# A change to a kernel

A Trainium2 kernel in Tile. Each change is traced through the code before it is run; then its result is given, and at the end why.

## The inputs

From the reference program:

~~~python
D_MODEL = 1024
BATCH = 1
SEQ = 1024
DEPTH = 1
DEC_BATCH = 8
DEC_SEQ = 4
PAST_LEN = 8192
PAGE_SIZE = 128
A_WIDTH = D_MODEL // 2
A_HEAD_DIM = 64
A_HEADS = A_WIDTH // A_HEAD_DIM
A_DECAY_LORA = 64
A_AAA_LORA = 64
A_MV_LORA = 32
A_GATE_LORA = 128
GN_EPS_A = 64e-5
B_WIDTH = D_MODEL - A_WIDTH
B_HEADS = 4
B_DV = B_WIDTH // B_HEADS
B_DK = B_DV // 2
B_KW = B_HEADS * B_DK
B_GATE_LORA = 16
GLA_LOGIT_NORM = 16.0
GLA_CHUNK = 64
RMS_EPS = 1e-5
D_FF = 2816
CONV_W = 3
ALPHA = (2 * DEPTH) ** 0.25
BETA = (8 * DEPTH) ** -0.25
LN_EPS = 1e-5
SHIFT_W = 3 * A_WIDTH + A_DECAY_LORA + A_AAA_LORA + A_GATE_LORA
GLA_IN_W = 2 * B_KW + 2 * B_WIDTH + B_GATE_LORA
IN_W = SHIFT_W + GLA_IN_W
kernel_name = 'hybrid_rwkv7_gla_convglu_step'
_first_inputs = setup_inputs
_narrow_inputs = setup_inputs
~~~

The reference program's inputs, by name, type and shape:

~~~text
x_prompt: float32 [1, 1024, 1024]
x_sample: float32 [8, 4, 1024]
state_rwkv: float32 [1, 8, 8, 64, 64]
state_shift: float32 [1, 8, 1, 1792]
state_gla: float32 [1, 8, 4, 64, 128]
state_conv: float32 [1, 8, 2, 2816]
w_in: float32 [1, 1024, 3344]
tok_mu: float32 [1, 1792]
w0: float32 [1, 512]
w_lora_up: float32 [1, 64, 512]
a0: float32 [1, 512]
a_lora_up: float32 [1, 64, 512]
g_lora_up: float32 [1, 128, 512]
k_k: float32 [1, 512]
k_a: float32 [1, 512]
r_k: float32 [1, 8, 64]
lnx_g: float32 [1, 512]
lnx_b: float32 [1, 512]
vres_bias: float32 [0, 512]
vres_down: float32 [0, 512, 32]
vres_up: float32 [0, 32, 512]
gla_f_up: float32 [1, 16, 256]
gla_f_bias: float32 [1, 256]
gla_norm_g: float32 [1, 128]
w_out: float32 [1, 1024, 1024]
ln1_g: float32 [1, 1024]
ln1_b: float32 [1, 1024]
w_up: float32 [1, 1024, 5632]
conv_w: float32 [1, 3, 2816]
conv_b: float32 [1, 2816]
w_down: float32 [1, 2816, 1024]
ln2_g: float32 [1, 1024]
ln2_b: float32 [1, 1024]
~~~

## The kernel

This version passes the check below. Parts that the changes do not touch are left out, as marked.

~~~python
import math
from contextlib import ExitStack
import concourse.bass as bass
import concourse.tile as tile
from concourse import mybir
from concourse.masks import make_identity
from concourse._compat import with_exitstack
F32 = mybir.dt.float32
F32R = mybir.dt.float32r
I32 = mybir.dt.int32
AF = mybir.ActivationFunctionType
ALU = mybir.AluOpType
AX = mybir.AxisListType
PSUM = bass.MemoryType.PSUM
P = 128
# ... lines 16 to 18 left out
NB = 8
NS = 4
NSAM = NB * NS
NT = NP + NSAM
# ... lines 23 to 44 left out
):
# ... lines 46 to 48 left out
        t, mode = 0.0, (P, P)
# ... lines 50 to 57 left out
        def matmul(self, out, lhsT, rhs, **kw):
            self.count(lhsT.shape[0], math.prod(lhsT.shape[1:]), math.prod(rhs.shape[1:]),
                       2 if rhs.dtype == F32 else 1)
            return nc.tensor.matmul(out, lhsT, rhs, **kw)
# ... lines 62 to 65 left out
    cp = ctx.enter_context(tc.tile_pool(name="cp", bufs=1))
    right = ExitStack()
    p1 = right.enter_context(tc.tile_pool(name="p1", bufs=1, side="right"))
# ... lines 69 to 74 left out
    ident = cp.tile([P, P], F32, name="ident")
    make_identity(nc, ident)
    mask = p1.tile([P, P], F32, name="mask")
    rep32 = p1.tile([P, 68 + NB], F32, name="rep32")
    smask, seqp, mhalf, mrow = rep32[:, 0:64], rep32[:, 64:72], rep32[:, 72:74], rep32[:, 74:76]
    seqf = p1.tile([P, NB, NB, NS], F32, name="seqf")
# ... lines 81 to 92 left out
    hwa = p1.tile([P, 8], F32, name="hwa")
    hng = p1.tile([P, 1], F32, name="hng")
    sst = p1.tile([P, NSHIFT, NB], F32, name="sst")
# ... lines 96 to 104 left out
    obs = cp.tile([P, KT, NSAM], F32, name="obs")
    sbon = p1.tile([P, 4, NSAM], F32, name="sbon")
    cx = ExitStack()
    psx = ExitStack()
    p2 = cx.enter_context(tc.tile_pool(name="p2", bufs=1))
# ... lines 110 to 112 left out
    pr = psx.enter_context(tc.tile_pool(name="pr", bufs=1, space=PSUM))
# ... lines 114 to 116 left out
    class Thread:
        def __init__(self, gen):
            self.gen, self.due, self.blocked, self.alive, self.free, self.prio = gen, 0.0, None, True, True, 0.0
# ... lines 120 to 126 left out
        def step(self):
# ... lines 128 to 130 left out
            item = next(self.gen, None)
            self.free, self.pe = False, True
            if item is None:
                self.alive, self.free = False, True
            elif not isinstance(item, tuple):
                self.due = pe.t + item
            elif item[0] == "off":
                self.due, self.pe = pe.t + item[1], False
            elif item[0] == "done":
                events.add(item[1])
            elif item[0] in ("wait", "until"):
                self.blocked = item[1]
                self.free = True
            elif item[0] == "free":
                events.discard(item[1])
            elif item[0] == "prio":
                self.prio = item[1]
# ... lines 148 to 174 left out
    def s1(shape, name, i):
        return rr_.tile(shape, F32, name=name, tag=f"s{i}")
# ... lines 177 to 180 left out
    def win_tile(c0, m=P, raws=(None, None)):
        out = []
        for raw, k0 in zip(raws, (0, 4)):
# ... lines 184 to 190 left out
    def gemm(ps, ws, s, e, m=P):
# ... lines 192 to 202 left out
    def otile(tag="o"):
        return po.tile([P, 512], F32, name="ops" + tag, tag=tag)
    def ttile():
        return pt.tile([P, 512], F32, name="t", tag="t")
    def s3(ap):
        return ap.rearrange("p (b t) -> p b t", t=NS)
    def c3(ap):
        return ap[:, 0:512].rearrange("p (c t) -> p c t", t=CH)
    def rsqrt_ln(out, src, bias, scale):
        act.activation(out, src, AF.Ln, bias=bias, scale=scale)
        act.activation(out, out, AF.Exp, scale=-0.5)
    def rows_rsqrt(cols, n, v0, v1, op0, op1):
        ps = ttile()
        for j in range((n + P - 1) // P):
# ... lines 217 to 223 stand in the diff
            pool.memset(a[:, 8:10], 1.0)
            dve.tensor_scalar(a[0:32, 8:10], ps[0:32, 8:10], v0, v1, op0, op1)
        dve.tensor_scalar(a[:, 0:8], ps[:, 0:8], v0, v1, op0, op1)
        dve.tensor_scalar(y.bitcast(I32), a.bitcast(I32), -0.5, 1597463007.0, ALU.mult, ALU.add)
        for _ in range(3):
            dve.scalar_tensor_tensor(t, a, -0.5, y, ALU.mult, ALU.mult)
            dve.tensor_tensor(t, t, y, ALU.mult)
            dve.scalar_tensor_tensor(y, t, 1.5, y, ALU.add, ALU.mult)
        return y
    def pair_rsqrt(sq, n, *ops):
        y = rows_rsqrt([(sq, sel2, 0)], n, *ops)
        act.copy(sq[:, 0:512].rearrange("p (a c) -> p a c", c=64), y[:, 0:8].unsqueeze(2).to_broadcast([P, 8, 64]))
        return y
    def pair_spread(ye):
        ps = ttile()
        for j in range(4):
            pe.transpose(ps[:, j * P:(j + 1) * P], ye[:, j * P:(j + 1) * P], ident)
# ... lines 241 to 244 left out
    def rwkv_inverse(Q):
# ... lines 246 to 265 left out
        for t in range(1, 16):
            dve.tensor_tensor(tm[:, 0:t, 0:t], tt[:, 0:t, 0:t],
                              la[:, t:t + 1, 0:t].to_broadcast([P, t, t]), ALU.mult)
# ... lines 269 to 290 left out
        ps = ttile()
        for c in range(8):
            for h in range(2):
                for q in range(2):
                    r0 = 64 - 64 * h + 32 * q
                    r = slice(r0, r0 + 32)
                    pe.matmul(ps[r, 32 * c:32 * c + 32], E[r, c, 0, 1 - h, 32 * q:32 * q + 32],
                              t16[r, c, :], start=True, stop=True, tile_position=(r0, r0))
# ... lines 299 to 301 left out
        ps = ttile()
        pv = ps[:, 0:256].rearrange("p (c j t) -> p c j t", c=8, j=2)
        for c in range(8):
            for h in range(2):
                r0 = 64 - 64 * h
                r = slice(r0, r0 + 32)
                pe.matmul(pv[r, c, 1, :], x32[r, c, :], yb[r, c, 0:16],
                          start=True, stop=True, tile_position=(r0, r0))
                for q in range(2):
                    r0 = 64 - 64 * h + 32 * q
                    r = slice(r0, r0 + 32)
                    pe.matmul(pv[r, c, 0, :], yb[r, c, :], x32[r, c, 16:32],
                              start=True, stop=True, tile_position=(r0, r0))
# ... lines 315 to 323 left out
        ps = ttile()
        for c in range(8):
            for h in range(2):
                a_, b_ = 64 - 64 * h, 96 - 64 * h
                pe.matmul(ps[b_:b_ + 32, 32 * c:32 * c + 32], E[a_:a_ + 32, c, 0, 1 - h, 32:64],
                          t32[a_:a_ + 32, c, :], start=True, stop=True, tile_position=(a_, b_))
# ... lines 330 to 334 left out
        ps = ttile()
        for c in range(8):
            for h in range(2):
                a_, b_ = 64 * h, 64 * h + 32
                pe.matmul(ps[a_:a_ + 32, 32 * c:32 * c + 32], yb[b_:b_ + 32, c, :],
                          x32[b_:b_ + 32, c, :], start=True, stop=True, tile_position=(b_, a_))
# ... lines 341 to 346 left out
    def rwkv_values(Q):
# ... lines 348 to 350 left out
        ps, pv = ttile(), ttile()
        for c in range(8):
            for h in range(2):
                pe.matmul(ps[oth[h], c * CH:(c + 1) * CH], E[own[h], c, 0, 1 - h, :], UV[own[h], c, own[h]],
                          start=True, stop=True, tile_position=(64 * h, 64 - 64 * h))
        for c in range(8):
            for h in range(2):
                pe.matmul(pv[own[h], c * CH:(c + 1) * CH], bkT[own[h], c, own[h]], UV[own[h], c, own[h]],
                          start=True, stop=True, tile_position=(64 * h, 64 * h))
        act.copy(Q.RU, ps.rearrange("p (c v) -> p c v", c=8))
        dve.tensor_tensor(Q.YS, pv.rearrange("p (c v) -> p c v", c=8),
                          Q.pcs.unsqueeze(2).to_broadcast([P, 8, 64]), ALU.mult)
# ... lines 363 to 365 left out
    def rwkv_chunks(Q):
        E, UV, bkT, ar, pcs, RU, YS = Q.E, Q.UV, Q.bkT, Q.ar, Q.pcs, Q.RU, Q.YS
        osb = Q.osb = p1.tile([P, 512], F32, name="osb", tag="gosb")
# ... lines 369 to 375 left out
        for c in range(8):
            S = Ss[c]
            pS = rr_.tile([P, 64], F32, name="pS", tag="pS")
            pool.tensor_tensor(pS, S, pcs[:, c:c + 1].to_broadcast([P, 64]), ALU.mult)
            pool.tensor_tensor(pS, pS, YS[:, c, :], ALU.add)
            rp = pr.tile([P, 512], F32, name="rp", tag="r")
            pe.matmul(rp[:, 0:64], az[c // 2 % 2][:, c % 2, :], S, start=True, stop=True)
# ... lines 383 to 385 left out
            dve.tensor_tensor(Rt, rp[:, 0:64], RU[:, c, :], ALU.add)
            yield ("off", L1)
            up = pr.tile([P, 512], F32, name="up", tag="r")
# ... lines 389 to 398 left out
        ops = otile()
        for c in range(8):
            for h in range(2):
                pe.matmul(ops[own[h], c * CH:(c + 1) * CH], Ss[c][own[h], :], ar[own[h], c, 1, :],
                          start=c == 0, stop=False, tile_position=(64 * h, 64 * h), skip_group_check=True)
        for c in range(8):
            for h in range(2):
                pe.matmul(ops[own[h], c * CH:(c + 1) * CH], UV[:, c, own[h]], E[:, c, 1, 1 - h, :],
                          start=False, stop=c == 7, tile_position=(0, 64 * h), skip_group_check=True)
        act.copy(osb, ops)
        pool.tensor_copy(srw[Q.p], Ss[8])
        yield L2
    def rwkv_tail(Q):
        p, on = Q.p, Q.osb
        sq = p1.tile([P, 512], F32, name="sqo", tag="sqo")
        yield 1.0
        oc = ttile()
        pe.matmul(oc, cmat, on, start=True, stop=True)
        act.activation(sq, oc, AF.Square)
        act.copy(on, oc)
        yield 1.5
        pair_rsqrt(sq, 512, 1.0 / 64, GN_EPS, ALU.mult, ALU.add)
        yield 4.0
        rs = pair_spread(sq)
        dve.scalar_tensor_tensor(on, on, col(V_LG + p), rs, ALU.mult, ALU.mult)
        dve.scalar_tensor_tensor(on, on, col(V_LB + p), Q.bon, ALU.add, ALU.add)
        yield 1.5
        gp_ = ttile()
        pe.matmul(gp_, gw[:, p * P:p * P + P], Q.H.gx[:, 0:512], start=True, stop=True)
        dve.tensor_tensor(on, on, gp_, ALU.mult)
        sp.dma_start(od[Q.i // 4][:, p, :], on)
        yield 1.0
    def rwkv_samples(g):
# ... lines 432 to 438 stand in the diff
        Us = [us[:, 0], us[:, 1]]
        for a in range(2):
            for h in range(2):
                for j in range(2):
                    sp.dma_start(nat[a][64 * j:64 * j + 64, :, 64 * h:64 * h + 64],
                                 state_rwkv[0, j::2, 4 * g + 2 * a + h].rearrange("b v k -> v b k"))
        yield 4.0
        for a in range(2):
            ps = ttile()
# ... lines 448 to 455 stand in the diff
            for h in range(2):
                r = slice(64 * h, 64 * h + 64)
                pe.matmul(ps[r, 64 * a:64 * a + 64], sbk[r, p].rearrange("p a b -> p (a b)"),
                          sar[r, p].rearrange("p a b -> p (a b)"), start=True, stop=True,
                          tile_position=(64 * h, 64 * h))
        dve.tensor_tensor(Es, ps[:, 0:128].rearrange("p (a t) -> p a t", a=2),
                          smask.unsqueeze(1).to_broadcast([P, 2, 64]), ALU.mult)
        yield 1.0
        ps = ttile()
        for a in range(2):
            p = 2 * g + a
            pe.transpose(ps[0:32, a * P:(a + 1) * P], sv[:, p, :], ident)
            pe.transpose(ps[0:64, (2 + a) * P:(3 + a) * P], sbk[:, p].rearrange("p a b -> p (a b)"), ident)
        psv = ps.rearrange("p (i a c) -> p i a c", i=2, a=2)
        for h in range(2):
            hs = slice(64 * h, 64 * h + 64)
# ... lines 472 to 492 stand in the diff
            up = pr.tile([P, 512], F32, name="up", tag="r")
            upv = up[:, 0:128].rearrange("p (a v) -> p a v", a=2)
            nx = suv if it == 2 else Us[it]
            for h in range(2):
                o = slice(64 * h, 64 * h + 32)
                for a in range(2):
                    pe.matmul(up[o, 64 * a:64 * a + 64], Es[o, a, 0:32], cur[o, a, :], start=True, stop=True,
                              tile_position=(64 * h, 64 * h))
# ... lines 501 to 519 stand in the diff
        yield 1.0
        oc = ttile()
        pe.matmul(oc[:, 0:64], cmat, osb, start=True, stop=True)
        act.activation(sq, oc[:, 0:64], AF.Square)
        act.copy(osb, oc[:, 0:64])
        for a in range(2):
            p = 2 * g + a
            sps = pss.tile([P, 512], F32, name="sps", tag="s")
            for h in range(2):
                r = slice(64 * h, 64 * h + 64)
                pe.matmul(sps[r, :], sbt[r, a, :], ue[r, a].rearrange("p a b -> p (a b)"), start=True, stop=True,
                          tile_position=(64 * h, 64 * h))
            dve.tensor_tensor(s0t[:, a], s0t[:, a], sps.rearrange("p (b v) -> p b v", b=NB), ALU.add)
            pool.tensor_tensor(s0t[:, a], s0t[:, a], spc[:, p, :].unsqueeze(2).to_broadcast([P, NB, 64]), ALU.mult)
        yield 1.0
        vp = ttile()
        pe.matmul(vp[:, 0:64], ones2, sq, start=True, stop=True)
        rsqrt_ln(sq, vp[:, 0:64], e_gn, 1.0 / 64)
        dve.tensor_tensor(on, osb, sq, ALU.mult)
        gp_ = ttile()
        for a in range(2):
            p = 2 * g + a
            onp = on[:, 32 * a:32 * a + 32]
            act.activation(onp, onp, AF.Identity, scale=col(V_LG + p), bias=col(V_LB + p))
# ... lines 544 to 548 left out
        for a in range(2):
            p = 2 * g + a
            ps = ttile()
            for b in range(4):
                pe.transpose(ps[:, b * P:(b + 1) * P],
                             s0t[:, a, 2 * b:2 * b + 2, :].rearrange("p a b -> p (a b)"), ident)
# ... lines 555 to 559 left out
    def gla_chain(gp, hf, st):
        qa, ep, kT, S, n, blocks = st["qa"], st["ep"], st["kT"], st["S"], st["n"], st["blocks"]
        osb = [pl.tile([P, 544], F32, name="gosb", tag="gos2", bufs=2) for h in range(2)]
        for c in range(8):
            if c % 4 == 0:
                ops = otile("og")
            pS = pl.tile([P, P], F32, name="gpS", tag="gpS", bufs=2)
            sps = pss.tile([P, 512], F32, name="gsps", tag="s")
            for h in range(2):
# ... lines 569 to 571 left out
                dve.tensor_scalar_mul(pS[own, :], S[h][own, c, :], pcv)
                pe.matmul(sps[own, 0:P], kT[oth, c, :], S[h][oth, c, :], start=True, stop=True,
                          tile_position=(64 - 64 * h, 64 * h))
                dst = S[h][own, c + 1, :] if c < 7 else sgl[gp][own, :]
                dve.scalar_tensor_tensor(dst, sps[own, 0:P], pcv, pS[own, :], ALU.mult, ALU.add)
            for h in range(2):
                o = 256 * h + c % 4 * CH
                pe.matmul(ops[:, o:o + CH], S[h][:, c, :], qa[h][:, c * CH:(c + 1) * CH],
                          start=True, stop=True)
            if c % 4 == 3:
                for h in range(2):
                    act.copy(osb[h][:, CH * (c - 3):CH * (c + 1)], ops[:, 256 * h:256 * h + 256])
            yield GY
        if n > 512:
            yield from gla_samples(gp, st, osb)
        sqs = [pl.tile([P, 544], F32, name="gsq", tag=f"qa{h}") for h in range(2)]
        for h in range(2):
            act.activation(sqs[h][:, 0:n], osb[h][:, 0:n], AF.Square)
# ... lines 590 to 593 left out
        for h in range(2):
            t = osb[h]
            for s in range(0, n, 512):
                e = min(s + 512, n)
                rs = ttile()
                for r in range(s, e, P):
                    w, c = min(P, n - r), r // P * 2 + h
                    pe.transpose(rs[:, r - s:r - s + w], y[0:w, c:c + 1].to_broadcast([w, P]), ident[0:w, 0:w])
# ... lines 602 to 607 left out
    def gla_samples(gp, st, osb):
        qa, ep, kT, S, kt_ = st["qa"], st["ep"], st["kT"], st["S"], st["kt"]
        s0 = st["s0"]
        ps = ttile()
        As = pl.tile([P, 32], F32, name="As", tag="As")
        for h in range(2):
            r = slice(64 * h, 64 * h + 64)
            o = slice(64 - 64 * h, 96 - 64 * h)
            pe.matmul(ps[o, 0:32], kt_[r, 512:544], qa[h][r, 512:544], start=True, stop=True,
# ... lines 617 to 633 stand in the diff
            ve = pl.tile([P, 4, P], F32, name="ve", tag="vb")
            sps = pss.tile([P, 512], F32, name="gsps", tag="s")
            for h in range(2):
                r = slice(64 * h, 64 * h + 64)
                o = slice(64 - 64 * h, 96 - 64 * h)
                dve.tensor_tensor(ve[o], S[h][o, 8:9, :].to_broadcast([32, 4, P]),
                                  seqp[o, 4 * j:4 * j + 4].unsqueeze(2).to_broadcast([32, 4, P]), ALU.mult)
                pe.matmul(sps[r, :], kT[o, 8, :], ve[o].rearrange("p a b -> p (a b)"),
                          start=True, stop=True, tile_position=(64 - 64 * h, 64 * h))
            sb = s0[j]
            dve.tensor_tensor(sb, sb, sps.rearrange("p (b v) -> p b v", b=4), ALU.add)
            pool.tensor_tensor(sb, sb, pcb[:, 4 * j:4 * j + 4].unsqueeze(2).to_broadcast([P, 4, P]), ALU.mult)
# ... lines 646 to 653 left out
    def shifted(H, c0, xs, ws=None):
        ft = c0 // P
        ws = ws or win_tile(c0)
        mu, halo_ = col(V_MU + ft), halo[:, ft:ft + 1]
        def add_prev(out, prev):
            dve.scalar_tensor_tensor(out, prev, mu, out, ALU.mult, ALU.add)
        for s, e in H.blocks:
            ps = gtile()
            yield from gemm(ps, ws, s, e)
            ep = min(e, 512)
            m = ep - s
            act.activation(xs[:, s:e], ps[:, 0:e - s], AF.Identity, scale=omu[:, ft:ft + 1])
            add_prev(xs[:, s + 1:ep], ps[:, 0:m - 1])
            add_prev(xs[:, s:s + 1], halo_)
            dve.tensor_copy(halo_ if H.base + ep < NP else nsh[:, ft, 0:1], ps[:, m - 1:m])
            if e > 512:
                pv, xv = s3(ps[:, 512 - s:544 - s]), s3(xs[:, 512:544])
                add_prev(xv[:, :, 1:], pv[:, :, 0:NS - 1])
                add_prev(xv[:, :, 0], sst[:, ft, :])
                dve.tensor_copy(nsh[:, ft, 1:9], pv[:, :, NS - 1])
    def small_mm(H, terms, fn):
        for s, e in H.blocks:
            ps = gtile()
            for i, (lhsT, rhs) in enumerate(terms):
# ... lines 678 to 683 stand in the diff
            for t0 in range(0, H.n, P):
                w, i = min(P, H.n - t0), len(tiles)
                if H.sam:
                    xt = (px.tile([P, 512], F32, name="xt", tag=("wh", "wl")[i // 4], bufs=4) if i < 8 else
                          p2.tile([P, 512], F32, name="xt", tag=("e1", "e3")[i - 8]))
                else:
                    tag, bufs = (("wraw", 3), ("wh", 4), ("wl", 4))[i % 3]
                    xt = px.tile([P, 512], F32, name="xt", tag=tag, bufs=bufs)
                sp.dma_start(xt[:w, :], rtok(H.base + t0 if t0 < 512 else NP)[:, 512 * g:512 * g + 512])
# ... lines 693 to 696 left out
        for i, (t0, w, g, xt) in enumerate(tiles):
            if i % 2 == 0 or i > 3 and not H.sam:
                ps = ttile()
            else:
                ps = gtile() if i < 4 else otile("og" if i % 4 == 1 else "o")
            for j in range(4):
                pe.transpose(ps[:, j * P:j * P + w], xt[:w, j * P:(j + 1) * P], ident[:w, :w])
# ... lines 704 to 708 left out
    def half_start(H, ws=(None, None)):
# ... lines 710 to 713 left out
        yield from shifted(H, 1536, lx, ws[0])
        act.activation(lx[0:64, 0:n], lx[0:64, 0:n], AF.Tanh)
        for i, t in enumerate((lws, las)):
# ... lines 717 to 719 left out
        H.gx = gx = p1.tile([P, 544], F32, name="gx", tag="gx", bufs=2)
        yield from shifted(H, 1664, gx, ws[1])
        act.activation(gx[:, 0:n], gx[:, 0:n], AF.Tanh, scale=0.5)
        dve.tensor_scalar(gx[:, 0:n], gx[:, 0:n], 0.5, 0.5, ALU.mult, ALU.add)
        if H.sam:
            pool.tensor_copy(gxs, gx[:, 512:544])
    def rwkv_prep(Q):
        H, p = Q.H, Q.p
        n, sam = H.n, H.sam
        pcs = Q.pcs = rr_.tile([P, 8], F32, name="pcs", tag="pcs", bufs=3)
        pc0 = p * P
# ... lines 731 to 740 stand in the diff
        act.activation(k2[:, 0:n], aa[:, 0:n], AF.Identity, scale=col(V_KA + p), bias=oka[:, p:p + 1])
        cum = p2.tile([P, 544], F32, name="cum", tag="e3")
        dve.tensor_tensor_scan(cum[:, 0:n], smk[:, 0:n], sw[:, 0:n], 0.0, ALU.mult, ALU.add)
        pp = s1([P, 8, CH + 1], "pp", 1)
        pool.memset(pp[:, :, 0:1], 1.0)
        act.activation(pp[:, :, 1:], cum[:, 0:512].rearrange("p (c t) -> p c t", t=CH), AF.Exp, scale=-DEC)
        pool.tensor_copy(pcs, pp[:, :, CH])
        if sam:
            pps = rr_.tile([P, NB, NS + 1], F32, name="pps", tag="pps")
            pool.memset(pps[:, :, 0:1], 1.0)
            act.activation(pps[:, :, 1:], s3(cum[:, 512:544]), AF.Exp, scale=-DEC)
# ... lines 752 to 759 stand in the diff
        act.activation(sq[:, 0:n], k[:, 0:n], AF.Square, scale=col(V_KK + p))
        rr = s1([P, 544], "r", 3)
        yield from shifted(H, pc0, rr)
        y = pair_rsqrt(sq, n, 1e-24, 0.0, ALU.max, ALU.add)
        if Q.i >= 2:
            yield ("wait", f"C{Q.i - 2}")
        Q.E = rr_.tile([P, 8, 2, 2, CH], F32, name="E", tag="E", bufs=2)
        Q.UV = rr_.tile([P, 8, P], F32, name="UV", tag="UV", bufs=2)
        Q.bkT = rr_.tile([P, 8, P], F32, name="bkT", tag="bkT", bufs=2)
# ... lines 769 to 771 left out
        dve.scalar_tensor_tensor(kk[:, 0:512], k[:, 0:512], col(V_KK + p), pair_spread(sq), ALU.mult, ALU.mult)
        if sam:
            ps = ttile()
            for h in range(2):
                pe.matmul(ps[64 * h:64 * h + 64, 0:32], y[0:32, 8 + h:9 + h].to_broadcast([32, 64]), ident[0:32, 0:32],
                          start=True, stop=True, tile_position=(0, 64 * h))
# ... lines 778 to 781 left out
        pool.tensor_tensor(ba[:, 0:n], kk[:, 0:n], aa[:, 0:n], ALU.mult)
        dve.scalar_tensor_tensor(arp[:, :, 0, :], c3(kk), -1.0, pp[:, :, 0:CH], ALU.mult, ALU.mult)
        if sam:
            dve.scalar_tensor_tensor(s3(sar[:, p, 0, :]), s3(kk[:, 512:544]), -1.0, pps[:, :, 0:NS],
# ... lines 786 to 794 left out
        if sam:
            dve.tensor_tensor(s3(sar[:, p, 1, :]), s3(rr[:, 512:544]), pps[:, :, 1:], ALU.mult)
# ... lines 797 to 800 left out
        yield from shifted(H, 1024 + pc0, v)
# ... lines 802 to 807 left out
    def post(Q, bk, rk2, v):
        H, p, arp = Q.H, Q.p, Q.ar
        for i in range(2):
            pss_ = [ttile(), ttile()]
# ... lines 812 to 815 left out
            for h in range(2):
                dve.tensor_tensor(Q.E[:, 4 * i:4 * i + 4, :, 1 - h, :],
                                  pss_[h].rearrange("p (n k j) -> p n k j", n=4, k=2),
                                  mask.rearrange("p (k j) -> p k j", k=2).unsqueeze(1).to_broadcast([P, 4, 2, CH]),
                                  ALU.mult)
            yield PY
        for i in range(2):
            ps = ttile()
            for c in range(4):
                pe.transpose(ps[:, c * P:(c + 1) * P], bk[:, 4 * i + c].rearrange("p a b -> p (a b)"), ident)
# ... lines 826 to 832 left out
        yield from small_mm(H, [(ones2, rk2)], bonus)
        ps = ttile()
        for i in range(4):
            pe.transpose(ps[:, i * P:(i + 1) * P], v[:, i * P:(i + 1) * P], ident)
# ... lines 837 to 852 left out
        H.fl = fl = p2.tile([32, 544], F32, name="fl", tag="fl")
# ... lines 854 to 860 left out
    def gla_prep(H, gp, st):
# ... lines 862 to 865 left out
        e2 = pl.tile([P, 544], F32, name="ge2", tag="e2")
        def dec(ps, s, e):
            dve.tensor_scalar(e1[:, s:e], ps, col(V_FB + gp), 0.0, ALU.add, ALU.min)
            act.activation(e2[:, s:e], ps, AF.Abs, bias=col(V_FB + gp))
        yield from small_mm(H, [(fw[:, gc0:gc0 + P], H.fl)], dec)
        act.activation(e2[:, 0:n], e2[:, 0:n], AF.Exp, scale=-1.0)
        act.activation(e2[:, 0:n], e2[:, 0:n], AF.Ln, bias=e_one)
# ... lines 873 to 875 left out
        ep = pl.tile([P, 544], F32, name="gep", tag="gep")
        act.activation(ep[:, 0:n], cum[:, 0:n], AF.Exp, scale=1.0 / 16)
        en = cum
        act.activation(en[:, 0:n], cum[:, 0:n], AF.Exp, scale=-1.0 / 16)
        qa = [pl.tile([P, 544], F32, name=f"qa{h}", tag=f"qa{h}") for h in range(2)]
        kt_ = pl.tile([P, 544], F32, name="kt_", tag="kt")
        ws = win_tile(1792 + gc0)
        for s, e in blocks:
            ps = gtile()
            yield from gemm(ps, ws, s, e)
            for h in range(2):
                r = slice(64 * h, 64 * h + 64)
                dve.scalar_tensor_tensor(qa[h][r, s:e], ps[r, 0:e - s], 0.125, ep[r, s:e],
                                         ALU.mult, ALU.mult)
        ws = win_tile(2048 + gc0)
        for s, e in blocks:
            ps = gtile()
            yield from gemm(ps, ws, s, e)
# ... lines 894 to 896 left out
        kT = pl.tile([P, 9, CH], F32, name="kT", tag="kT")
        S = [pl.tile([P, 9, P], F32, name=f"SV{h}", tag=f"SV{h}") for h in range(2)]
        for h in range(2):
            own = slice(64 * h, 64 * h + 64)
            oth = slice(64 - 64 * h, 128 - 64 * h)
            pool.tensor_copy(S[h][own, 0, :], sgl[gp][own, :])
            ws = win_tile(2304 + 2 * gc0 + h * P)
            vb = pl.tile([P, 544], F32, name="vb", tag="vb")
            for s, e in blocks:
                ps = gtile()
                yield from gemm(ps, ws, s, e)
                act.copy(vb[:, s:e], ps[:, 0:e - s])
            ps = ttile()
            for c in range(8):
                pe.matmul(ps[oth, c * CH:(c + 1) * CH], kt_[own, c * CH:(c + 1) * CH],
                          qa[h][own, c * CH:(c + 1) * CH], start=True, stop=True,
                          tile_position=(64 * h, 64 - 64 * h))
            dve.tensor_tensor(qa[h][oth, 0:512].rearrange("p (c t) -> p c t", t=CH),
                              ps[oth, :].rearrange("p (c t) -> p c t", t=CH),
                              mask[oth, 64:128].unsqueeze(1).to_broadcast([64, 8, CH]), ALU.mult)
            if h == 0:
                ps = ttile()
                for i in range(4):
                    pe.transpose(ps[:, i * P:(i + 1) * P], kt_[:, i * P:(i + 1) * P], ident)
# ... lines 921 to 925 left out
                if sam:
                    ps = ttile()
                    pe.transpose(ps[0:32, 0:P], kt_[:, 512:544], ident)
# ... lines 929 to 931 left out
            ps = ttile()
            for i in range(4):
                pe.transpose(ps[:, i * P:(i + 1) * P], vb[:, i * P:(i + 1) * P], ident)
            for par in range(2):
                act.copy(S[h][oth, par:8:2, :],
                         ps[64 * par:64 * par + 64, :].rearrange("p (i j) -> p i j", i=4))
            if sam:
                ps = ttile()
                pe.transpose(ps[0:32, 0:P], vb[:, 512:544], ident)
                act.copy(S[h][64 - 64 * h:96 - 64 * h, 8, :], ps[0:32, 0:P])
            yield ("safe",)
        st.update(qa=qa, ep=ep, kT=kT, S=S, n=n, blocks=blocks, kt=kt_)
        if sam:
            s0 = [pl.tile([P, 4, P], F32, name=f"gs0{j}", tag=("e2", "e5")[j]) for j in range(2)]
            for j in range(2):
                for h in range(2):
                    sp.dma_start(s0[j][64 * h:64 * h + 64],
                                 state_gla[0, 4 * j:4 * j + 4, 2 * gp + h].rearrange("b k v -> k b v"))
            st["s0"] = s0
        yield ("done", f"Q{H.hf}{gp}")
        sg = []
        for h in range(2):
            t = pl.tile([P, 544], F32, name="sg", tag="sg", bufs=2)
            ws = win_tile(2816 + 2 * gc0 + h * P)
            for s, e in blocks:
                ps = gtile()
                yield from gemm(ps, ws, s, e)
                act.activation(t[:, s:e], ps[:, 0:e - s], AF.Tanh, scale=0.5)
# ... lines 960 to 964 left out
    def seq(*gens):
        for it in gens:
            yield from it
    def constants():
# ... lines 969 to 975 left out
        for j in range(2):
            r = smask[0:32, 32 * j:32 * j + 32].rearrange("p (a b) -> p a b", a=NB)
            pool.affine_select(out=r, in_=r, pattern=[[NS, NB], [1, NS]], compare_op=ALU.is_ge,
                               fill=0.0, base=j - 1, channel_multiplier=-1)
            pool.affine_select(out=r, in_=r, pattern=[[-NS, NB], [0, NS]], compare_op=ALU.is_ge,
                               fill=0.0, base=0, channel_multiplier=1)
        r = seqp[0:32, :]
        pool.affine_select(out=r, in_=r, pattern=[[-NS, NB]], compare_op=ALU.is_ge,
                           fill=0.0, base=0, channel_multiplier=1)
        pool.affine_select(out=r, in_=r, pattern=[[NS, NB]], compare_op=ALU.is_ge,
                           fill=0.0, base=NS - 1, channel_multiplier=-1)
# ... lines 987 to 993 left out
        pool.memset(seqf, 0.0)
        for b in range(NB):
            pool.memset(seqf[:, b, b, :], 1.0)
# ... lines 997 to 1000 left out
        pool.tensor_tensor(cmat, ident, cmat, ALU.add)
# ... lines 1002 to 1004 left out
        pool.memset(smk[:, 512:544].rearrange("p (c t) -> p c t", t=NS)[:, :, 0:1], 0.0)
    def small_loads():
        with tc.tile_pool(name="p0", bufs=1, side="right") as p0:
# ... lines 1008 to 1022 left out
            pv = ttile()
            pe.transpose(pv[:, 0:NV], vr, ident[0:NV, 0:NV])
# ... lines 1025 to 1027 left out
            dve.tensor_scalar(hwa, vec[:, V_W0:V_W0 + 8], 0.5, 0.0, ALU.mult, ALU.add)
            dve.tensor_scalar(hng, col(V_NG), 0.5, 0.0, ALU.mult, ALU.add)
            sr = p0.tile([NB, NSHIFT * P], F32, name="sr")
            sp.dma_start(sr, state_shift.rearrange("o b z c -> (o b z) c"))
            pv = ttile()
            for n in range(NSHIFT):
                pe.transpose(pv[:, NB * n:NB * (n + 1)], sr[:, n * P:(n + 1) * P], ident[0:NB, 0:NB])
            dve.tensor_copy(sst.rearrange("p a b -> p (a b)"), pv[:, 0:NB * NSHIFT])
    Hs = []
    for hf, (base, n, blocks) in enumerate(HALVES):
        H = Half()
        H.hf, H.base, H.n, H.blocks, H.sam = hf, base, n, blocks, n > 512
        H.st = [{}, {}]
# ... lines 1041 to 1043 left out
    for _ in load_x(H0, lambda k0: raws.append(win_load(1536, k0))):
# ... lines 1045 to 1049 left out
    pl = pls.enter_context(tc.tile_pool(name="pl", bufs=1, side="right"))
    pool.memset(halo, 0.0)
    ws0.append(win_tile(1664))
    lww, lwa, lwl = [p2.tile([P, 512], F32R, name=f"lw{i}") for i in range(3)]
    lws, las = [p2.tile([P, 544], F32R, name=f"ls{i}") for i in range(2)]
    for i, (t, src) in enumerate(((lww, w_lora_up), (lwa, a_lora_up))):
# ... lines 1056 to 1060 left out
        pool.tensor_tensor(lwl[r, :], raw[r, :], f(t[r, :]), ALU.subtract)
# ... lines 1062 to 1066 left out
    srw = [rr_.tile([P, 64], F32, name=f"srw{p}", tag=f"S{p}") for p in range(4)]
# ... lines 1068 to 1073 left out
    gxs = p1.tile([P, NSAM], F32, name="gxs")
    sar = p1.tile([P, 4, 2, NSAM], F32, name="sar")
    sbk = p1.tile([P, 4, 2, NSAM], F32, name="sbk")
    sv = p1.tile([P, 4, NSAM], F32, name="sv")
    spc = p1.tile([P, 4, NB], F32, name="spc")
    Qs = [Pair(i) for i in range(8)]
    def chain_c():
        for Q in Qs:
# ... lines 1082 to 1088 left out
            yield from rwkv_chunks(Q)
            yield ("done", f"C{Q.i}")
    def chain_p():
        for Q in Qs:
# ... lines 1093 to 1096 left out
            yield from Q.post
            yield ("done", f"P{Q.i}")
    def chain_i():
        for Q in Qs:
            yield ("wait", f"P{Q.i}")
            yield 3.0
            yield from rwkv_inverse(Q)
            yield ("done", f"I{Q.i}")
    def chain_t():
        for Q in Qs:
            yield ("wait", f"C{Q.i}")
            yield from rwkv_tail(Q)
            yield ("done", f"T{Q.i}")
    def chain_g():
        for hf, H in enumerate(Hs):
            for g in range(2):
                yield ("wait", f"Q{hf}{g}")
                yield 2.0
                yield from gla_chain(g, hf, H.st[g])
                for q in range(2):
                    if (1, 2)[q] == 2 * hf + g:
                        yield ("wait", "P3")
                        yield ("wait", "C7" if hf * g else "P3")
                        yield from rwkv_samples(q)
                yield ("done", f"D{hf}{g}")
    def stream_r():
        for hf, H in enumerate(Hs):
            if hf:
                yield ("wait", "G0")
                yield from load_x(H)
                yield ("done", "X1")
            yield ("wait", "lock")
            yield from half_start(H, *([] if hf else [ws0]))
# ... lines 1130 to 1133 left out
            for Q in Qs[4 * hf:4 * hf + 4]:
                yield ("prio", R_PRIO[Q.i])
                yield ("wait", "lock")
                yield from rwkv_prep(Q)
                yield ("free", "lock")
    def stream_g():
        last = None
        for hf, H in enumerate(Hs):
            yield ("wait", f"X{hf}")
            yield ("prio", G_PRIO[2 * hf])
            yield from gla_f(H)
            for g in range(2):
# ... lines 1146 to 1148 left out
                yield from gla_prep(H, g, H.st[g])
                last = f"{hf}{g}"
            yield ("done", f"G{hf}")
    def stream_w():
        yield ("prio", 9.0)
        yield ("wait", "T7")
        yield from fetch_wout()
# ... lines 1156 to 1159 left out
        for t0 in range(0, NT, P):
# ... lines 1161 to 1163 left out
            yield from wout(t0)
    def delay_posts(stream):
        pend, t0 = [], 0.0
        for item in stream:
            if isinstance(item, tuple) and item[0] == "post":
                if not pend:
                    t0 = pe.t
                pend.append(item[1])
                continue
            wait = isinstance(item, tuple) and item[0] == "wait" and item[1] not in events
            if pend and wait and pe.t - t0 < POST:
                yield ("until", t0 + POST)
            if pend and (wait or pe.t - t0 > POST):
                for gen in pend:
                    yield from gen
                pend = []
            yield item
        for gen in pend:
            yield from gen
    def state_out():
        for g in range(2):
            ps = ttile()
            for a in range(2):
                pe.transpose(ps[0:64, a * P:(a + 1) * P], srw[2 * g + a], ident)
# ... lines 1188 to 1193 left out
    def shift_out():
        for g in range(4):
            m = min(4, NSHIFT - 4 * g)
            ps = ttile()
            for j in range(m):
                pe.transpose(ps[0:9, j * P:(j + 1) * P], nsh[:, 4 * g + j, :], ident)
# ... lines 1200 to 1207 left out
    def fetch_wout():
        e = [rr_.tile([P, 2, D], F32, name="woe", tag="E", bufs=2) for _ in range(2)]
# ... lines 1210 to 1263 left out
    def conv_consts():
# ... lines 1265 to 1267 left out
        ps = ttile()
        pe.transpose(ps[:, 0:4 * NF], cr, ident[0:4 * NF, 0:4 * NF])
        dve.tensor_copy(W.cvec.rearrange("p a b -> p (a b)"), ps[:, 0:4 * NF])
        ps = ttile()
        for n0 in range(0, NF, 8):
# ... lines 1273 to 1275 left out
            for n in range(m):
                pe.transpose(ps[:, 16 * (n0 + n):16 * (n0 + n + 1)], scr[:, n * P:(n + 1) * P], ident[0:16, 0:16])
# ... lines 1278 to 1304 left out
    def stats(q, halves, w):
# ... lines 1306 to 1310 left out
        act.activation(mv[:w, 1:2], mv[:w, 1:2], AF.Sqrt, bias=e_ln[:w])
        dve.reciprocal(mv[:w, 1:2], mv[:w, 1:2])
        return mv
    def wout(t0):
# ... lines 1315 to 1325 left out
        for i, k0 in enumerate((4, 6, 0, 2)):
# ... lines 1327 to 1334 left out
            for hn in range(2):
                ps = pss_[hn]
                cs = slice(512 * hn, 512 * hn + 512)
                for k in range(2):
                    wh, wl = W.wos[k0 + k]
                    pe.matmul(ps[:w, :], oh[:, k, :w], wh[:, cs], start=i + k == 0, stop=False)
                    pe.matmul(ps[:w, :], ol[:, k, :w], wh[:, cs], start=False, stop=False)
                    pe.matmul(ps[:w, :], oh[:, k, :w], wl[:, cs], start=False, stop=i + k == 4)
                yield 1.28
        xi = xz if t0 else W.x0
        for hn in range(2):
            cs = slice(512 * hn, 512 * hn + 512)
            dve.scalar_tensor_tensor(xi[:w, cs], xi[:w, cs], ALPHA, pss_[hn][:w, :], ALU.mult, ALU.add)
# ... lines 1348 to 1353 left out
        for g in range(2):
            cs = slice(512 * g, 512 * g + 512)
            z = xz[:w, cs]
            dve.scalar_tensor_tensor(z, xi[:w, cs], mv[:w, 0:1], W.g1b[0][:w, cs], ALU.subtract, ALU.mult)
            dve.scalar_tensor_tensor(z, z, mv[:w, 1:2], W.g1b[1][:w, cs], ALU.mult, ALU.add)
# ... lines 1359 to 1362 left out
    def wpost(t0, w, xz):
        x1, xo = (W.xa, t0) if t0 < 512 else (W.xb, t0 - 512)
        for g in range(2):
            ps = ttile()
            for j in range(4):
                k = 4 * g + j
                pe.transpose(ps[:, j * P:j * P + w], xz[:w, k * P:(k + 1) * P], ident[:w, :w])
# ... lines 1370 to 1373 left out
            if t0 >= T0:
                act.activation(W.yc[:, 4 * g:4 * g + 4, t0 - T0:t0 - T0 + w], pv, AF.Copy, scale=ALPHA)
# ... lines 1376 to 1382 left out
    with ExitStack() as c3_:
# ... lines 1384 to 1395 left out
        def ustile():
            turn[0] += 1
            return gtile() if turn[0] % 4 in (1, 2) else ttile()
        def upproj(i):
            gwh, gwl = wup(i * P) if i else W.first
            gp = q1.tile([P, 1080], F32, name="gp", tag="gp")
            gps = gp[:, 1026:1074].rearrange("p (b t) -> p b t", t=NS + 2)
            pool.memset(gp[:, 0:2], 0.0)
            pool.tensor_copy(gps[:, :, 0:2], sct[:, i, :].rearrange("p (b j) -> p b j", j=2))
            for s, e in fb:
                ps = ustile()
                up_gemm(ps, gwh, gwl, s, e)
                if i == 0 and s == 0:
                    for _ in W.late:
# ... lines 1410 to 1412 left out
                if e > NP:
                    act.copy(gps[:, :, 2:], ps[:, NP - s:NT - s].rearrange("p (b t) -> p b t", t=NS))
# ... lines 1415 to 1420 left out
            pool.tensor_copy(ncv[:, i, 2:18].rearrange("p (b j) -> p b j", j=2), gps[:, :, NS:NS + 2])
# ... lines 1422 to 1424 left out
            for s, e in fb:
# ... lines 1426 to 1431 left out
                if e > NP:
                    sv_ = q2.tile([P, NB, NS], F32, name="svv", tag="svv")
                    src = ac[:, 1024:1072].rearrange("p (b t) -> p b t", t=NS + 2)[:, :, 2:]
                    dve.tensor_tensor(sv_, src, ps[:, NP - s:NT - s].rearrange("p (b t) -> p b t", t=NS), ALU.mult)
# ... lines 1436 to 1438 left out
        def down_tok(ws, hs, t, first):
            y = W.ya[t // 4][:, t % 4, :]
            ts_ = slice(t * P, (t + 1) * P)
            for hn in range(2):
                cs = slice(512 * hn, 512 * hn + 512)
                ps = pdn.tile([P, 512], F32, name="dn", tag="dn")
                for j in range(len(ws)):
                    wh, wl = ws[j]
                    hh, hl = hs[j]
                    pe.matmul(ps, hh[:, ts_], wh[:, cs], start=j == 0, stop=False)
                    pe.matmul(ps, hl[:, ts_], wh[:, cs], start=False, stop=False)
                    pe.matmul(ps, hh[:, ts_], wl[:, cs], start=False, stop=j == len(ws) - 1)
                if first:
                    dve.scalar_tensor_tensor(y[:, cs], y[:, cs], ALPHA, ps, ALU.mult, ALU.add)
                else:
                    dve.tensor_tensor(y[:, cs], y[:, cs], ps, ALU.add)
# ... lines 1455 to 1466 left out
        def norm_out(t0, w, halves, last=False):
            mv = stats(q2, halves, w)
            yt = q3.tile([P, D], F32, name="yt", tag="yt", bufs=3)
            for g in range(2):
                cs = slice(512 * g, 512 * g + 512)
                y, g_, b_ = yt[:w, cs], g2b[0][:w, cs], g2b[1][:w, cs]
# ... lines 1473 to 1475 left out
                else:
                    nb = q2.tile([P, 1], F32, name="nb", tag="nb")
                    dve.scalar_tensor_tensor(nb[:w], mv[:w, 0:1], -1.0, mv[:w, 1:2], ALU.mult, ALU.mult)
                    act.activation(y, halves[g], AF.Identity, scale=mv[:w, 1:2], bias=nb[:w])
                    pool.tensor_tensor(y, y, g_, ALU.mult)
                    pool.tensor_tensor(y, y, b_, ALU.add)
                if T0 - 2 * P <= t0 < T0:
                    sp.dma_start(ytok(t0)[:, cs], y)
            if not T0 - 2 * P <= t0 < T0:
                sp.dma_start(ytok(t0), yt[:w, :])
        def conv_out(g):
            m = min(4, NF - 4 * g)
            ps = pdn.tile([P, 512], F32, name="dn", tag="dn")
            for j in range(m):
                pe.transpose(ps[0:18, j * P:(j + 1) * P], ncv[:, 4 * g + j, :], ident)
# ... lines 1491 to 1521 left out
        for t0 in range(T0, NT, P):
            w = min(P, NT - t0)
            pss_ = []
            for g in range(2):
                ps = ustile()
                for j in range(4):
                    pe.transpose(ps[:w, j * P:(j + 1) * P], W.yc[:, 4 * g + j, t0 - T0:t0 - T0 + w], ident)
# ... lines 1529 to 1557 left out
~~~

## The check

Each version is built for the chip and then run in the instruction-level simulator with its race detector on. The run must end, and the outputs must be finite and agree with the reference within bounds. A version can fail by a data race, a semaphore race, a deadlock, NaN or inf, wrong values, a read of memory that it has not written, or a refusal by the build. The simulator fills memory that was never written with NaN and refuses most reads of bytes that still belong to an earlier tile. Tile gives a tile its slot at its first write; tiles of one tag take their slots in the order in which the code first writes them, while other ready work may be reordered; a deadlock over slots is found when the kernel is built.

## Change 1, to the kernel above

~~~diff
--- before.py
+++ after.py
@@ -217,7 +217,9 @@
             w = min(P, n - P * j)
             for sq, sel, c in cols:
                 m = sel.shape[1]
-                pe.matmul(ps[0:w, 2 * j + c:2 * j + c + m], sq[:, P * j:P * j + w], sel, start=True, stop=True)
+                pe.matmul(ps[0:w, 32 * (2 * j + c):32 * (2 * j + c + m)], sq[:, P * j:P * j + w],
+                          sel.unsqueeze(2).to_broadcast([P, m, 32]), start=True, stop=True)
+        ps = ps.rearrange("p (x r) -> p x r", r=32)[:, :, 0]
         st = p1.tile([P, 3, 10], F32, name="rst", tag="rst", bufs=2)
         a, y, t = [st[:, i, 0:10 if n > 512 else 8] for i in range(3)]
         if n > 512:
@@ -432,7 +434,7 @@
         nat = [pl.tile([P, 4, P], F32, name=f"nat{a}", tag=f"qa{a}") for a in range(2)]
         s0t = pl.tile([P, 2, NB, 64], F32, name="s0t", tag="SV0")
         ue = pl.tile([P, 2, NB, 64], F32, name="ue", tag="SV1")
-        ax = pl.tile([P, 2, NB, NSAM], F32, name="ax", tag="kt")
+        ax = [pl.tile([P, NB, 2, NSAM], F32, name=f"ax{a}", tag=("kt", "vb")[a]) for a in range(2)]
         small = pl.tile([P, 4, 2, 64], F32, name="small", tag="gos2", bufs=2)
         Es, suv, sbt, Rs = [small[:, i] for i in range(4)]
         us = pl.tile([P, 2, 2, 64], F32, name="us", tag="gos2", bufs=2)
@@ -448,8 +450,9 @@
             for b in range(4):
                 pe.transpose(ps[:, b * P:(b + 1) * P], nat[a][:, b, :], ident)
             act.copy(s0t[:, a].rearrange("p b v -> p (b v)"), ps)
-            dve.tensor_tensor(ax[:, a], sar[:, 2 * g + a, 0:1, :].to_broadcast([P, NB, NSAM]),
-                              seqf.rearrange("p a b t -> p a (b t)"), ALU.mult)
+            dve.tensor_tensor(ax[a], sar[:, 2 * g + a].unsqueeze(1).to_broadcast([P, NB, 2, NSAM]),
+                              seqf.rearrange("p a b t -> p a (b t)").unsqueeze(2).to_broadcast([P, NB, 2, NSAM]),
+                              ALU.mult)
         ps = ttile()
         for a in range(2):
             p = 2 * g + a
@@ -472,21 +475,24 @@
             act.copy(suv[64 * h + 32:64 * h + 64], psv[0:32, 0, :, hs])
             act.copy(sbt[hs], psv[0:64, 1, :, hs])
         yield 1.5
-        rp = pr.tile([P, 512], F32, name="rp", tag="r")
+        ops = otile("og")
         for a in range(2):
+            cs = slice(64 * a, 64 * a + 64)
             for h in range(2):
                 r = slice(64 * h, 64 * h + 64)
-                o = slice(64 * h, 64 * h + 32)
+                for b in range(NB):
+                    pe.matmul(ops[r, cs], ax[a][r, b].rearrange("p i t -> p (i t)"), s0t[r, a, b, :],
+                              start=a + b == 0, stop=False, tile_position=(64 * h, 64 * h), skip_group_check=True)
+                    if b == 3:
+                        yield 0.0
+            for h in range(2):
                 kr = slice(64 * h + 32, 64 * h + 64)
-                for b in range(NB):
-                    pe.matmul(rp[o, 64 * a:64 * a + 64], ax[r, a, b, :], s0t[r, a, b, :], start=b == 0, stop=False,
-                              tile_position=(64 * h, 64 * h))
-                pe.matmul(rp[o, 64 * a:64 * a + 64], Es[kr, a, 0:32], suv[kr, a, :], start=False, stop=True,
-                          tile_position=(64 * h + 32, 64 * h))
-        rpv = rp[:, 0:128].rearrange("p (a v) -> p a v", a=2)
+                pe.matmul(ops[64 * h:64 * h + 32, cs], Es[kr, a, 0:32], suv[kr, a, :], start=False, stop=True,
+                          tile_position=(64 * h + 32, 64 * h), skip_group_check=True)
+            yield 0.0
         for h in range(2):
             o = slice(64 * h, 64 * h + 32)
-            act.copy(Rs[o], rpv[o])
+            act.copy(Rs[o], ops[o, 0:128].rearrange("p (a v) -> p a v", a=2))
         yield 1.0
         cur = Rs
         for it in range(3):
@@ -501,19 +507,22 @@
                 dve.tensor_tensor(nx[o], Rs[o], upv[o], ALU.add)
             cur = nx
             yield 1.0
+        for a in range(2):
+            for h in range(2):
+                r = slice(64 * h, 64 * h + 64)
+                pe.matmul(ops[64 * h + 32:64 * h + 64, 64 * a:64 * a + 64], Es[r, a, 32:64], suv[r, a, :],
+                          start=False, stop=True, tile_position=(64 * h, 64 * h + 32), skip_group_check=True)
+            dve.tensor_tensor(ue[:, a], suv[:, a:a + 1, :].to_broadcast([P, NB, 64]),
+                              seqp.unsqueeze(2).to_broadcast([P, NB, 64]), ALU.mult)
+        ost = pl.tile([P, P], F32, name="ost", tag="gpS", bufs=2)
+        act.copy(ost, ops[:, 0:128])
+        yield 1.0
         ops = otile("og")
         for a in range(2):
-            p = 2 * g + a
-            for h in range(2):
-                r = slice(64 * h, 64 * h + 64)
-                for b in range(NB):
-                    pe.matmul(ops[r, 32 * a + NS * b:32 * a + NS * b + NS], s0t[r, a, b, :],
-                              sar[r, p, 1, NS * b:NS * b + NS], start=b == 0, stop=False,
-                              tile_position=(64 * h, 64 * h), skip_group_check=True)
-                pe.matmul(ops[r, 32 * a:32 * a + 32], suv[r, a, :], Es[r, a, 32:64], start=False, stop=True,
-                          tile_position=(64 * h, 64 * h), skip_group_check=True)
-            dve.tensor_tensor(ue[:, a], suv[:, a:a + 1, :].to_broadcast([P, NB, 64]),
-                              seqp.unsqueeze(2).to_broadcast([P, NB, 64]), ALU.mult)
+            for h in range(2):
+                o = slice(64 * h + 32, 64 * h + 64)
+                pe.matmul(ops[64 * h:64 * h + 64, 32 * a:32 * a + 32], ost[o, 64 * a:64 * a + 64], ident[o, o],
+                          start=True, stop=True, tile_position=(64 * h + 32, 64 * h))
         ons = pl.tile([P, 4, NSAM * 2], F32, name="ons", tag="kT")
         osb, sq, on = ons[:, 0], ons[:, 1], ons[:, 2]
         act.copy(osb, ops[:, 0:64])
@@ -617,17 +626,34 @@
                       tile_position=(64 * h, 64 - 64 * h))
             dve.tensor_tensor(As[o, :], ps[o, 0:32], smask[o, 32:64], ALU.mult)
         yield 1.0
-        for h in range(2):
-            r = slice(64 * h, 64 * h + 64)
+        qx = [pl.tile([P, 4, NSAM], F32, name="qx", tag="gpS", bufs=2) for j in range(2)]
+        for j in range(2):
+            for h in range(2):
+                r = slice(64 * h, 64 * h + 64)
+                dve.tensor_tensor(qx[j][r], qa[h][r, 512:544].unsqueeze(1).to_broadcast([64, 4, NSAM]),
+                                  seqf[r, 4 * j:4 * j + 4].rearrange("p a b t -> p a (b t)"), ALU.mult)
+        ops = otile("og")
+        for b in range(NB):
+            for h in range(2):
+                r = slice(64 * h, 64 * h + 64)
+                pe.matmul(ops[64 * h:64 * h + 32, 0:P], qx[b // 4][r, b % 4, :], s0[b // 4][r, b % 4, :],
+                          start=b == 0, stop=False, tile_position=(64 * h, 64 * h), skip_group_check=True)
+        for h in range(2):
             o = slice(64 - 64 * h, 96 - 64 * h)
-            ops = otile("og")
-            for b in range(NB):
-                pe.matmul(ops[:, NS * b:NS * b + NS], s0[b // 4][r, b % 4, :],
-                          qa[h][r, 512 + NS * b:512 + NS * b + NS], start=b == 0, stop=False,
-                          tile_position=(64 * h, 0), skip_group_check=True)
-            pe.matmul(ops[:, 0:32], S[h][o, 8, :], As[o, :], start=False, stop=True,
-                      tile_position=(64 - 64 * h, 0), skip_group_check=True)
-            act.copy(osb[h][:, 512:544], ops[:, 0:32])
+            pe.matmul(ops[64 * h:64 * h + 32, 0:P], As[o, :], S[h][o, 8, :], start=False, stop=True,
+                      tile_position=(64 - 64 * h, 64 * h), skip_group_check=True)
+        ogs = pl.tile([P, P], F32, name="ogs", tag="gpS", bufs=2)
+        for h in range(2):
+            o = slice(64 * h, 64 * h + 32)
+            act.copy(ogs[o], ops[o, 0:P])
+        yield 1.0
+        ps = ttile()
+        for h in range(2):
+            o = slice(64 * h, 64 * h + 32)
+            pe.matmul(ps[:, 32 * h:32 * h + 32], ogs[o, :], ident[o, o], start=True, stop=True,
+                      tile_position=(64 * h, 0))
+        for h in range(2):
+            act.copy(osb[h][:, 512:544], ps[:, 32 * h:32 * h + 32])
         yield 1.0
         pcb = s3(ep[:, 512:544])[:, :, NS - 1]
         for j in range(2):
@@ -678,6 +704,9 @@
                 pe.matmul(ps[:, 0:e - s], lhsT, rhs[:, s:e], start=i == 0, stop=i == len(terms) - 1)
             fn(ps[:, 0:e - s], s, e)
             yield (e - s) / 600.0
+    def take(gen, n):
+        for _, item in zip(range(n), gen):
+            yield item
     def load_x(H, between=None):
         tiles = []
         for g in range(2):
@@ -731,10 +760,15 @@
         cs = slice(pc0, pc0 + P)
         sw = p2.tile([P, 544], F32, name="sw", tag="e1")
         aa = s1([P, 544], "aa", 0)
-        yield from small_mm(H, [(lww[:, cs], lws), (lwl[0:64, cs], lws[0:64])], lambda ps, s, e: act.activation(
-            sw[:, s:e], ps, AF.Tanh, bias=hwa[:, p:p + 1], scale=0.5))
-        yield from small_mm(H, [(lwa[:, cs], las), (lwl[64:128, cs], las[64:128])], lambda ps, s, e: act.activation(
-            aa[:, s:e], ps, AF.Tanh, bias=hwa[:, 4 + p:5 + p], scale=0.5))
+        k = s1([P, 544], "k", 2)
+        main = shifted(H, 512 + pc0, k)
+        yield from take(main, 9)
+        for out, lw, ls, lo, bias in ((sw, lww, lws, slice(0, 64), hwa[:, p:p + 1]),
+                                      (aa, lwa, las, slice(64, 128), hwa[:, 4 + p:5 + p])):
+            for item in small_mm(H, [(lw[:, cs], ls), (lwl[lo, cs], ls[lo])], lambda ps, s, e: act.activation(
+                    out[:, s:e], ps, AF.Tanh, bias=bias, scale=0.5)):
+                yield item
+                yield from take(main, 9)
         dve.tensor_scalar(sw[:, 0:n], sw[:, 0:n], 0.5, 0.5, ALU.mult, ALU.add)
         dve.tensor_scalar(aa[:, 0:n], aa[:, 0:n], 0.5, 0.5, ALU.mult, ALU.add)
         k2 = s1([P, 544], "k2", 4)
@@ -752,8 +786,7 @@
             pool.tensor_copy(spc[:, p, :], pps[:, :, NS])
         pin = cum
         act.activation(pin[:, 0:n], cum[:, 0:n], AF.Exp, scale=DEC)
-        k = s1([P, 544], "k", 2)
-        yield from shifted(H, 512 + pc0, k)
+        yield from main
         if Q.i:
             yield ("wait", f"P{Q.i - 1}")
         sq = p2.tile([P, 544], F32, name="sq", tag="e1")
~~~

### Trace

1. The hunks in order.
- `rows_rsqrt`: each matmul writes 32 copies per column into `ps` (tag "t"), and `ps` becomes a stride-32 view.
- `ax`: two tiles [P, 8, 2, 32] under tags "kt" and "vb".
- The `ax[a]` write covers both rows of `sar`.
- `rwkv_samples`: `rp` (tag "r") is replaced by `ops` (tag "og"), with M=64, `start=a + b == 0` and new yields.
- Output stage: more matmuls into the same `ops`, a new `ost` (tag "gpS"), a transpose by matmul into a second "og" tile.
- `gla_samples`: `qx` and `ogs` (tag "gpS"), one "og" tile, one `ttile()` written by both h.
- New helper `take`.
- `rwkv_prep`: `k` (tag s2) and its `shifted` start earlier, interleaved with `small_mm`.
- `yield from main` finishes `k`.

2. `rows_rsqrt` bounds. `pair_rsqrt` has c=0. The old reads `ps[:, 0:8]` over j=0..3 give m=2 for `sel2`. With n=544, j=0 writes columns 0:64, j=3 writes 192:256, and j=4 (w=32) writes 256:320, inside 512. The moving operand [P, 2, 32] has 64 elements for 64 columns. View index x reads column 32x, which holds the old column x, so x=8,9 reads 256 and 288 on partitions 0:32. Each matmul has `start=True, stop=True`, so nothing accumulates. The GLA caller's lines are left out. The Trainium skill does not say whether a moving operand may have a zero step.

3. `ax`. Each tile is 8·2·32·4 = 2048 bytes. The tags "kt" and "vb" already hold [P, 544] fp32, 2176 bytes, so nothing grows. Does "vb" cycle? For q=1, `chain_g` waits "C7" after `gla_chain(1, 1)`, and no `gla_prep` follows. For q=0 it runs after `gla_chain(1, 0)`. The lines where `stream_g` waits before its next `gla_prep` are left out. The only readers of `ax[a]` are the matmuls of step 4. Both `sar` rows are named writes in `rwkv_prep` under `if sam`. Row 1 is now read earlier in `rwkv_samples`, still after the wait on "P3".

4. Flags in `rwkv_samples`. At a=0, h=0, b=0 `start` is true and clears the bits of quadrants 0 and 1. At a=0, h=1, b=0 it clears quadrants 2 and 3, since M=64 from partition 64. For a=1, b=0 `start` is false, columns 64:128 have clear bits, and the matmul overwrites. The Trainium skill, "PSUM — Partial Sum Buffer", describes this idiom for disjoint columns. The `Es[kr, a, 0:32]` matmul adds on partitions 64h:64h+32. The late `Es[r, a, 32:64]` matmul adds on 64h+32:64h+64. No other `start` touches this tile between them.

5. Values there. `ops[64h + 32i + t, 64a + v]` is the sum over k of `sar[k, i, t]` times the state of t's sequence. Half i=0 is the old `rp`. Half i=1 is the old output, transposed. `ost[o, 64a:64a+64]` as stationary against `ident[o, o]` gives out[v, t] at partitions 64h:64h+64, columns 32a:32a+32, the old layout. `act.copy(ost, ops[:, 0:128])` reads bytes that step 4 writes in full.

6. Row tiles in that bank. The rows used are 64h and 64h+32. In the first `ops`, the row-64h and row-(64h+32) matmuls write the same bytes of quadrant 2h. The old `rp` chain printed the same pair with data overlap, so this pair is not new. In the final transposes, rows 32 and 96 write partitions 0:64 and 64:128, which are disjoint quadrants.

7. "gpS" slots, bufs=2. `qx` is 4·32·4 = 512 bytes, the size of `pS`. The order of first writes is pS c=0..7, `qx[0]`, `qx[1]`, `ogs`. `qx[0]` waits for pS c=6 and `qx[1]` for c=7, both read by earlier DVE work. `ogs` waits for `qx[0]`, whose last reader is the b=3 matmul, issued before the `ops` reads that fill `ogs`. `ost` follows released tiles. No cycle forms. The second "og" tile in `rwkv_samples` waits for the `ost` copy, which precedes it.

8. `gla_samples` accumulation. `qx[j][r]` is written for both h, so all 128 partitions are filled. At b=0 both h start, on quadrants 0 and 2. The loop b=1..7 adds. The closing matmul takes `As[o]` and `S[h][o, 8, :]` from row 64−64h and writes column tile 64h, which matches `tile_position`. For h=0, quadrant 0 gets row tile 0 and then row tile 64 on the same bytes. The old code had that overlap too. `ogs[o]` is written on 0:32 and 64:96, and only those partitions are read. The result is out[v, t], as `osb[h][:, 512:544]` expects.

9. The new transpose in `gla_samples`. One `ps = ttile()` serves both h.
- h=0: `ps[:, 0:32]`, operands on partitions 0:32, `tile_position=(0, 0)`, M=128.
- h=1: `ps[:, 32:64]`, operands on partitions 64:96, `tile_position=(64, 0)`, M=128.

Both outputs cover all four quadrants of one bank, from different row tiles, issued back to back with nothing between. Is there an order beyond the queue? The columns are disjoint, so no data dependency links them. Tile gives two TensorE instructions on one bank of one tile queue order only. The Trainium skill, "TensorE: Matmul & The Clock Gate", states that matmuls in distinct row groups run concurrently, although they start and end in program order. The PSUM page states that two writes from different row tiles of one tiling mode into one bank and quadrant raise the collision error at four or more fp32 columns, and these have 32. The old code avoided it: `ops = otile("og")` stood inside the h loop, and `post` takes `pss_ = [ttile(), ttile()]`, one per h. Both `act.copy` reads come after the pair, so they do not separate it. This is a bank conflict that no printed line closes.

10. `take`. `zip(range(n), gen)` draws from `range` first, so no item is lost at the ninth. An exhausted `main` yields nothing, and `yield from main` then ends at once. The lambda's `out` and `bias` are used within the same loop trip.

11. Moving `k`. `small_mm` calls `fn` before it yields, so it holds no "g" tile across a yield. `main` holds at most one while `small_mm` asks for another. The slot count of `gtile` is left out. `k` is now written before the wait on `P{Q.i - 1}` as before, only earlier. Its slot s2 waits for the prior holder's readers. The prior holder is the previous pair's `k`, some of whose readers are in lines left out. Within a half, the halo column of `ft` is private to this `shifted` call.

12. Weighing. Steps 2 to 8 and 10 close on indices, flags and slots. A slot deadlock from step 11 would come first, at the build, but it rests on unseen counts. The zero-step moving operand of step 2 is an open build risk. The pair of step 9 is issued in every `gla_samples` call, on every schedule, and is visible in the printed lines. The forecast is a PSUM bank conflict reported by the race detector at `ps[:, 32 * h:32 * h + 32]`.

Verdict before the run: it fails with a data race (chance of passing: 27 in 100).

### Result

The version failed with a data race.

~~~text
PsumBankConflict: PSUM bank conflict (core 0): PE WRITE(t_1761) and the earlier PE WRITE(t_1761) both use PSUM bank 2, partitions 0-31, and nothing orders them: the earlier instruction is PE instruction #908 and engine PE is only synchronized with PE instructions through #848. PSUM collision: two Tensor Engine matmuls from different row tiles (stationary operands at SBUF partitions 0 and 64, tiling mode 32x128) write the same PSUM bank quadrant (partitions 0-127 and 0-127) without ordering. The PE array runs different row tiles of one tiling mode concurrently; on trn2 this is NRT error 1004 (PSUM_COLLISION) at 4 or more fp32 columns per matmul and silently wrong sums at 1-2 columns.
Prior Instruction I-1762 :  PE Matmult wait:S[Activation_49]>=119 out=[dt.float32@t_1761_set:[[512, 128], [1, 32]]] in=[dt.float32@ident_61_set:[[128, 32], [1, 32]], dt.float32@ogs_1689_set:[[128, 32], [1, 128]]] start_tensor_calc=True stop_tensor_calc=True tile_size=(32, 128) tile_position=(0, 0)  update:S[PE_49]++1
Current Instruction I-1763 :  PE Matmult wait:S[Activation_49]>=120 out=[dt.float32@t_1761_set+32:[[512, 128], [1, 32]]] in=[dt.float32@ident_61_set+8256:[[128, 32], [1, 32]], dt.float32@ogs_1689_set+8192:[[128, 32], [1, 128]]] start_tensor_calc=True stop_tensor_calc=True tile_size=(32, 128) tile_position=(64, 0)  update:S[PE_49]++1
~~~

## Trying a fix

Step 9 found it: `t_1761` is the shared `ps = ttile()` in `gla_samples`, and I-1762 and I-1763 are its h=0 and h=1 transposes from row tiles 0 and 64 into bank 2. Each h needs its own tile, evacuated within its trip.

~~~diff
--- before.py
+++ after.py
@@ -648,11 +648,10 @@
             act.copy(ogs[o], ops[o, 0:P])
         yield 1.0
-        ps = ttile()
         for h in range(2):
             o = slice(64 * h, 64 * h + 32)
-            pe.matmul(ps[:, 32 * h:32 * h + 32], ogs[o, :], ident[o, o], start=True, stop=True,
+            ps = ttile()
+            pe.matmul(ps[:, 0:32], ogs[o, :], ident[o, o], start=True, stop=True,
                       tile_position=(64 * h, 0))
-        for h in range(2):
-            act.copy(osb[h][:, 512:544], ps[:, 32 * h:32 * h + 32])
+            act.copy(osb[h][:, 512:544], ps[:, 0:32])
         yield 1.0
         pcb = s3(ep[:, 512:544])[:, :, NS - 1]
~~~

Two live "t" tiles use different banks; if the slot is reused, h=1 waits for the h=0 copy. Neither case holds two tiles that need each other, so one slot suffices and no space is added. The transposes in `rwkv_samples` use rows 32 and 96 but disjoint quadrants. The remaining risk is a later fault in `rwkv_samples`, hidden by this stop, though its flags and indices recount correctly. Chance of passing: 86 in 100.

The patched version passed the check.

The run confirms the build, the slots and the values, in the simulator and not on a chip. The patch cures the fault: both transposes stay, and each h has its own tile. It gives up the shared tile; h=1 waits for the h=0 copy only if the slot is reused, and the slot count of "t" is left out. The check asked for no repair at any other place. No hunk was tested alone.

## Why change 1 failed

The Trainium skill, "PSUM — Partial Sum Buffer", gives the rule: different row tiles of one tiling mode may not write one bank and quadrant at once, and software must order them. Before the change, `ops = otile("og")` stood inside the h loop, so the matmuls of the two h did not share a PSUM tile. Within one h the closing matmul did write the loop's tile from the other row tile, but its operands have 32 rows where the loop's have 64, which is another tiling mode. A chip would be harmed whenever the two writes overlap (not run on a chip).

The trace in hindsight. The forecast was right, and step 9 decided it. Step 3 is false on q=1: `(1, 2)[q] == 2 * hf + g` puts it at hf=1, g=0, after `gla_chain(0, 1)`, where `hf * g` is 0 and the wait is on "P3", not "C7". `gla_prep` for hf=1, g=1, which takes "kt" and "vb" again, is still in `stream_g`'s loop. This did not bear on the failure.

Steps 6 and 8 closed their row-tile pairs in part on precedent in the old code. The patched version keeps those pairs and the simulator accepts them; the chip is not run.

Steps 2, 3 and 11 rested on left-out lines: the GLA caller, the waits in `stream_g`, the `gtile` slot count, some readers of the prior holder of s2. The patched version has all those edits, so the slot deadlock and a refusal of the zero-step moving operand are settled for build and simulator only.

To carry over. When a change puts the matmuls of a loop over h into one PSUM tile, compare their row `tile_position` and output partitions. Different row tiles of one tiling mode writing the same quadrants of one bank need separate tiles or an explicit order, since Tile gives two TensorE writes to one bank of one tile queue order only, at the same columns or at disjoint ones.
